# A change to a kernel

A Trainium2 kernel in raw Bass for eight cores. Each change is traced through the code before it is run; then its result is given, and at the end why.

## The inputs

From the reference program:

~~~python
D_MODEL = 1024
BATCH = 1
SEQ = 1024
DEPTH = 2
CONV_WIDTH = 5
NORM_EPS = 1e-5
SSD_HEADS = 16
SSD_HEAD_DIM = 64
SSD_INNER = SSD_HEADS * SSD_HEAD_DIM
SSD_STATE = 128
SSD_GROUPS = 2
SSD_CHUNK = 128
SSD_CONV_CH = SSD_INNER + 2 * SSD_GROUPS * SSD_STATE
GDN_HEADS = 8
GDN_HEAD_DIM = 128
GDN_INNER = GDN_HEADS * GDN_HEAD_DIM
GDN_CHUNK = 64
GDN_CONV_CH = 3 * GDN_INNER
EVEN_SPLITS = (SSD_INNER, SSD_CONV_CH, 2 * SSD_HEADS, GDN_CONV_CH, GDN_INNER, 2 * GDN_HEADS, 2 * GDN_HEADS)
EVEN_IN_COLS = sum(EVEN_SPLITS)
EVEN_MIX_WIDTH = SSD_INNER + GDN_INNER
ATTN_HEADS = 16
ATTN_KV_HEADS = 4
ATTN_REP = ATTN_HEADS // ATTN_KV_HEADS
ATTN_HEAD_DIM = 64
ATTN_WINDOW = 128
ATTN_BLOCK = ATTN_WINDOW
ATTN_SPLITS = (ATTN_HEADS * ATTN_HEAD_DIM, ATTN_KV_HEADS * ATTN_HEAD_DIM, ATTN_KV_HEADS * ATTN_HEAD_DIM)
ATTN_IN_COLS = sum(ATTN_SPLITS)
D_FF = 4 * D_MODEL
N_EVEN = (DEPTH + 1) // 2
N_ODD = DEPTH // 2
DEEPNORM_ALPHA = (2 * DEPTH) ** 0.25
~~~

The reference program's inputs, by name, type and shape, before any split over the cores:

~~~text
x: float32 [1, 1024, 1024]
even_w_in: float32 [1, 1024, 6720]
ssd_conv_w: float32 [1, 5, 1536]
ssd_conv_b: float32 [1, 1536]
ssd_dt_bias: float32 [1, 2, 16]
ssd_a_log: float32 [1, 2, 16]
ssd_d: float32 [1, 16]
ssd_norm_w: float32 [1, 1024]
gdn_conv_w: float32 [1, 5, 3072]
gdn_dt_bias: float32 [1, 2, 8]
gdn_a_log: float32 [1, 2, 8]
gdn_norm_w: float32 [1, 128]
even_w_out: float32 [1, 2048, 1024]
attn_w_qkv: float32 [1, 1024, 1536]
attn_sink: float32 [1, 16]
attn_w_o: float32 [1, 1024, 1024]
ln_mix_g: float32 [2, 1024]
ln_mix_b: float32 [2, 1024]
mlp_w1: float32 [2, 1024, 4096]
mlp_w2: float32 [2, 4096, 1024]
ln_ffn_g: float32 [2, 1024]
ln_ffn_b: float32 [2, 1024]
~~~

## The kernel

This version passes the check below. Parts that the changes do not touch are left out, as marked.

~~~python
from contextlib import ExitStack
import concourse.bass as bass
import concourse.mybir as mybir
import numpy as np
F32 = mybir.dt.float32
F32R = mybir.dt.float32r
ALU = mybir.AluOpType
ACT = mybir.ActivationFunctionType
AX = mybir.AxisListType.X
CORES = 8
P = 128
S = 1024
D = 1024
# ... lines 14 to 16 left out
WIN = NW * P
KT = D // P
HALF = 512
CONV = 5
PAD = CONV // 2
EPS = 1e-5
ALPHA = 4 ** 0.25
SSD_H, SSD_HD, SSD_G, SSD_N = 16, 64, 2, 128
# ... lines 25 to 35 left out
SLAB = 256
RING = 2
# ... lines 38 to 46 left out
BLK = P + 2 * PAD
WCOLS = WIN + 2 * PAD
TOK = WCOLS + NO * BLK
F_TAKE, F_KEEP, F_LAST, F_OWN, FLAGS = 0, NO, 2 * NO, 2 * NO + 1, 2 * NO + 1 + NW
ATTN_HEADS, ATTN_KV, ATTN_HD = 16, 4, 64
FF = 4 * D
# ... lines 53 to 58 left out
    def sb(self, name, shape, dt=F32):
        return self.ctx.enter_context(self.nc.sbuf_tensor(f"{self.name}_{name}", shape, dt))
    def sem(self, name):
        self.sems.append(self.nc.alloc_semaphore(name=f"{self.name}_{name}"))
        return self.sems[-1]
# ... lines 64 to 69 left out
def product(pe, out, wh, wl, xh, xl, first=True, last=True):
    pe.matmul(out, wh, xh, start=first, stop=False)
    pe.matmul(out, wh, xl, start=False, stop=False)
    return pe.matmul(out, wl, xh, start=False, stop=last)
def phase_masks(nc, A, mem):
    masks = {"le": (1, -1, 0), "gt": (-1, 1, -1), "ge": (-1, 1, 0), "lt": (1, -1, -1)}
    with ExitStack() as ctx:
# ... lines 77 to 80 left out
        with nc.Block() as block:
            @block.sync
            def _(sp):
# ... lines 84 to 86 left out
            def _(pool):
# ... lines 88 to 98 left out
def token_cols(c):
    first = PAD + c * P if c < NW else WCOLS + (c - NW) * BLK + PAD
    return slice(first, first + P)
class Tile:
    def __init__(self, n, slab, half, name, col, turn):
        self.n, self.slab, self.half, self.name = n, slab, half, name
# ... lines 105 to 117 left out
    def groups(self):
        half = (TOK - WCOLS) // 2
# ... lines 120 to 122 left out
    for slab, (name, col) in enumerate(IN_SLABS):
# ... lines 124 to 127 left out
def phase_in(nc, A, mem):
    ps, ident, flags = mem["ps"], mem["ident"], mem["flags"]
# ... lines 130 to 140 left out
    with ExitStack() as ctx:
        ph = Phase(nc, ctx, "in")
        sb, sem = ph.sb, ph.sem
        xh, xl = sb("xh", [P, KT, TOK], F32R), sb("xl", [P, KT, TOK], F32R)
        raw = sb("raw", [P, RING, KT * SLAB])
        wh, wl = sb("wh", [P, RING, KT * SLAB], F32R), sb("wl", [P, RING, KT * SLAB], F32R)
# ... lines 147 to 164 left out
        s_xl = sem("xl_done")
# ... lines 166 to 174 left out
        s_sum = sem("sum")
# ... lines 176 to 178 left out
        s_wh = sem("wh_done")
# ... lines 180 to 196 left out
        PIECE = KT * SLAB // 4
# ... lines 198 to 217 left out
        with nc.Block() as block:
            @block.sync
            def _(sp):
# ... lines 221 to 247 left out
            def _(pool):
# ... lines 249 to 251 left out
            def _(pe):
                def narrow_products():
                    pe.wait_ge(s_wl, split_count(NARROW_AT))
                    for c in (0, *range(NW, NT)):
# ... lines 256 to 258 left out
                        first = token_cols(c).start
# ... lines 260 to 335 left out
            def _(act):
# ... lines 337 to 343 left out
                def high(j):
# ... lines 345 to 374 left out
                def evacuate(t):
# ... lines 376 to 390 left out
                    ins = act.activation(out[:, 0:WCOLS], ps[:, b, 0:WCOLS], ACT.Copy)
                    if t.full:
                        ins = act.activation(out[:, WCOLS:].rearrange("p (g n) -> p g n", g=2),
# ... lines 394 to 398 left out
                    ins = act.activation(acc[:, 0:WIN], out[:, PAD:PAD + WIN], ACT.Copy, scale=tap)
                    if t.full:
                        ins = act.activation(acc[:, WIN:].rearrange("p (i n) -> p i n", n=P),
# ... lines 402 to 476 left out
            def _(dve):
# ... lines 478 to 484 left out
                def low(j):
# ... lines 486 to 491 left out
                def done(ins):
                    nonlocal n
                    n += 1
                    ins.then_inc(s_nv, 1)
                    dve.wait_ge(s_nv, n)
# ... lines 497 to 521 left out
                def convolve(t):
# ... lines 523 to 530 left out
                    for j in [j for j in range(CONV) if j != PAD]:
                        for v in when:
                            out = acc[:, 0:WIN] if v == 0 else sums[:, v - 1, :]
                            src = buf[:, j:j + WIN] if v == 0 else outside[:, v - 1, j:j + P]
                            if when[v]:
                                dve.wait_ge(s_tap, when[v])
                            ins = dve.scalar_tensor_tensor(out=out, in0=src, scalar=weight(v, j), in1=out, op0=ALU.mult,
# ... lines 538 to 568 left out
def phase_ssd(nc, A, mem):
    ps, flags, y = mem["ps"], mem["flags"], mem["mix"]
    W = SSD_H * SSD_HD
    GW = W // SSD_G
# ... lines 573 to 576 left out
    with ExitStack() as ctx:
        ph = Phase(nc, ctx, "sd")
        sb, sem = ph.sb, ph.sem
# ... lines 580 to 640 left out
        def cols(name, t, d, g=None):
# ... lines 642 to 645 left out
        with nc.Block() as block:
            @block.sync
            def _(sp):
# ... lines 649 to 662 left out
            def _(pool):
# ... lines 664 to 697 left out
            def _(pe):
# ... lines 699 to 797 left out
            def _(act):
# ... lines 799 to 838 left out
            def _(dve):
# ... lines 840 to 936 left out
def phase_gdn(nc, A, mem):
    ps, ident, flags, mix = mem["ps"], mem["ident"], mem["flags"], mem["mix"]
    B = 32
# ... lines 940 to 946 left out
    GRAMS = ((0, 1), (2, 3), (4, 5, 6, 7))
# ... lines 948 to 951 left out
    with ExitStack() as ctx:
        ph = Phase(nc, ctx, "gd")
        sb, sem = ph.sb, ph.sem
# ... lines 955 to 962 left out
        near, far = (mix[:, n, 0:D].rearrange("p (u i) -> p u i", i=P) for n in range(2)), mix[:, 2, 0:D]
        near = tuple(near)
        far = far.rearrange("p (u i) -> p u i", i=P)
        low, inv = sb("low", [P, 2, B, B]), sb("inv", [P, 2, B, B])
# ... lines 967 to 972 left out
        rest = mem["xt1"][:, 2 * NT * P + 256:].rearrange("p (n i) -> p n i", i=P)
# ... lines 974 to 1001 left out
        s_pxt, s_xt = two("pxt"), two("xt_done")
# ... lines 1003 to 1055 left out
        def half(a, at):
# ... lines 1057 to 1067 left out
        with nc.Block() as block:
            @block.sync
            def _(sp):
# ... lines 1071 to 1134 left out
            def _(pool):
# ... lines 1136 to 1154 left out
            def _(pe):
# ... lines 1156 to 1295 left out
            def _(act):
# ... lines 1297 to 1363 left out
                def scan(p):
# ... lines 1365 to 1370 left out
                    def window_values(s, j):
# ... lines 1372 to 1374 left out
                        for d in range(2):
                            t, c = way(j, d), 2 * p + s + d * GDN_H
                            src = ps[:, leave_bank(s), 2 * d * P:(2 * d + 1) * P]
# ... lines 1378 to 1387 left out
            def _(dve):
# ... lines 1389 to 1405 left out
                def prepare(h):
                    r, g, p, s = h % KEEP, h % 2, h // 2, h % 2
                    def masked(m):
# ... lines 1409 to 1413 left out
                        near = [t for t in GRAMS[m] if t < NW]
# ... lines 1415 to 1479 left out
                def scan(p):
# ... lines 1481 to 1487 left out
                    def outside_update(s, i):
# ... lines 1489 to 1494 left out
                        else:
                            dve.wait_ge(s_run[s], NO * p + i)
                            dve.scalar_tensor_tensor(out=run[:, s, :], in0=run[:, s, :],
                                                     scalar=column("etot", NW + i, H0 + 2 * p + s),
                                                     in1=part, op0=ALU.mult, op1=ALU.add).then_inc(s_run[s], 1)
                    def outside_take(s, i):
# ... lines 1501 to 1507 left out
                        else:
                            dve.wait_ge(s_take[s], (NO + 1) * p + i)
                            dve.scalar_tensor_tensor(out=forward, in0=run[:, s, :], scalar=flag, in1=forward, op0=ALU.mult,
                                                     op1=ALU.add).then_inc(s_take[s], 1)
# ... lines 1512 to 1537 left out
                    def window_from_state(s, j):
                        for d in range(2):
                            t = way(j, d)
                            c = 2 * p + s + d * GDN_H
                            out, src = out_tile(s, t), ps[:, enter_bank(s), (2 * d + 1) * P:(2 * d + 2) * P]
                            output_after(s, j, d)
                            if (j, d) in BEFORE:
                                dve.scalar_tensor_tensor(out=out, in0=src, scalar=einq[:, t, c:c + 1], in1=out, op0=ALU.mult,
                                                         op1=ALU.add).then_inc(s_o[s], 1)
                            else:
                                dve.tensor_scalar(out, src, einq[:, t, c:c + 1], None, ALU.mult).then_inc(s_o[s], 1)
                    def window_update(s, j):
                        dve.wait_ge(s_c[s], NW * p + j + 1)
                        if j < NW - 1:
                            for d in range(2):
# ... lines 1553 to 1556 left out
                                dve.scalar_tensor_tensor(out=to, in0=to, scalar=column("etot", way(j, d), c),
                                                         in1=ps[:, leave_bank(s), 2 * d * P:(2 * d + 1) * P], op0=ALU.mult,
                                                         op1=ALU.add).then_inc(s_st[s], 1)
                    def window_output(s, j):
                        for d in range(2):
# ... lines 1562 to 1564 left out
                            dve.scalar_tensor_tensor(out=out, in0=ps[:, leave_bank(s), (2 * d + 1) * P:(2 * d + 2) * P],
                                                     scalar=rn[:, 2 * p + s, NT + t:NT + t + 1], in1=out, op0=ALU.mult,
                                                     op1=ALU.add).then_inc(s_o[s], 1)
# ... lines 1568 to 1574 left out
class LayerNorm:
# ... lines 1576 to 1587 left out
    def add(self, dve, t, residual, product):
        dve.scalar_tensor_tensor(out=self.acc[:, t, :], in0=residual, scalar=ALPHA, in1=product.rearrange("p b n -> p (b n)"),
                                 op0=ALU.mult, op1=ALU.add).then_inc(self.s_sum, 1)
    def moments(self, dve, t):
        dve.wait_ge(self.s_sum, t + 1)
        for half in range(2):
            dve.bn_stats(self.stats[:, t, half, :], self.acc[:, t, half * HALF:(half + 1) * HALF]).then_inc(self.s_sta, 1)
# ... lines 1595 to 1612 left out
    def plus_shift(self, pool, t):
        pool.wait_ge(self.s_gain, t + 1)
        pool.tensor_tensor(self.acc[:, t, :], self.acc[:, t, :], self.shift[:, :], ALU.add).then_inc(self.s_done, 1)
OUT_SLABS = 2 * D // (2 * P)
PAIRS = FF // (2 * P)
def layer0_jobs():
    jobs = [("out", s) for s in range(OUT_SLABS)] + [("w1", 0)]
# ... lines 1620 to 1622 left out
def phase_layer0(nc, A, mem):
    ps, ident, mix, flags = mem["ps"], mem["ident"], mem["mix"], mem["flags"]
    xt1, xown, xown_t = mem["xt1"][:, :].rearrange("p (k t) -> p k t", k=KT), mem["xown"], \
        mem["xown_t"][:, :].rearrange("p (k t) -> p k t", k=KT)
    MK = 2 * D // P
    SIZE = 2 * D
    RAW = 3
    SPLITS = 3
    GROUPS = 4 * NW
    jobs = layer0_jobs()
    with ExitStack() as ctx:
        ph = Phase(nc, ctx, "l0")
        sb, sem = ph.sb, ph.sem
        raw = sb("raw", [P, RAW, SIZE])
        wh, wl = sb("wh", [P, SPLITS, SIZE], F32R), sb("wl", [P, SPLITS, SIZE], F32R)
# ... lines 1638 to 1644 left out
        pos, sqr = (mem[n][:, 0:2 * WIN].rearrange("p (f t) -> p f t", f=2) for n in ("xown_t", "xown"))
        hh, hl = sb("hh", [P, 2, 2, WIN], F32R), sb("hl", [P, 2, 2, WIN], F32R)
# ... lines 1647 to 1650 left out
        s_raw = [sem(f"raw{n}") for n in range(RAW)]
        s_wh = sem("wh_done")
        s_wl = sem("wl_done")
        s_used = sem("used")
# ... lines 1655 to 1665 left out
        s_hi = sem("hi")
        s_lo = sem("lo")
        s_res = sem("res")
        s_par = sem("par")
        s_xturn = sem("xturn")
        s_xhi = sem("xhi")
        s_xlo = sem("xlo")
        s_m1 = sem("m1")
# ... lines 1674 to 1676 left out
        s_hl = sem("hl_done")
# ... lines 1678 to 1685 left out
        def wait_used(eng, n):
            kind, s = jobs[n]
            if kind == "w1":
                eng.wait_ge(s_m1, 2 * s + 2)
            else:
                eng.wait_ge(s_used, sum(k != "w1" for k, _ in jobs[:n + 1]))
        def wait_block(eng, n, t):
            if t < NW - 1:
                eng.wait_ge(s_block, (0 if jobs[n][0] == "out" else NW - 1) + t + 1)
            else:
                wait_used(eng, n)
        def banks(b):
            return ps[:, b:b + 2, :].rearrange("p b (k c) -> p (b k) c", c=P)
        with nc.Block() as block:
            @block.sync
            def _(sp):
                def load(n):
                    kind, s = jobs[n]
                    if n >= RAW:
                        sp.wait_ge(s_wl, n - RAW + 1)
                    sp.dma_start(raw[:, n % RAW], A[{"out": "w_out", "w1": "w1_0", "w2": "w2_0"}[kind]][s]
                                 ).then_inc(s_raw[n % RAW], 16)
                sp.dma_start(gw[:, :], A["gdn_norm_w"].partition_broadcast(P)).then_inc(s_gw, 16)
                load(0)
                for t in range(NW):
                    sp.dma_start(gate[:, t, :], A["scr"][t * P:(t + 1) * P, SCR["gate"]:SCR["gate"] + D]).then_inc(s_gate, 16)
# ... lines 1712 to 1726 left out
                sp.dma_start(mem["w_k"][:, :], A["w_kv"][0][:, 0:L1_SIZE // 2]).then_inc(s_wk, 16)
                sp.wait_ge(s_wk, 16)
            @block.gpsimd
            def _(pool):
                pool.memset(eps[:, :], EPS).then_inc(s_eps, 1)
                def split(n):
                    pool.wait_ge(s_wh, n + 1)
                    pool.tensor_tensor(wl[:, n % SPLITS], raw[:, n % RAW], wh[:, n % SPLITS].bitcast(F32), ALU.subtract
                                       ).then_inc(s_wl, 1)
                def gated(t):
# ... lines 1737 to 1743 left out
                    pool.tensor_tensor(g, g, mix[:, t, D:], ALU.mult).then_inc(s_gated, 1)
# ... lines 1745 to 1762 left out
            def _(pe):
# ... lines 1764 to 1773 left out
                def rows_times(n, first, last, hi, lo):
                    for t in range(NW):
                        for half in range(2):
                            for k in range(2):
                                w = slice(k * D + half * HALF, k * D + (half + 1) * HALF)
                                ins = product(pe, ps[:, 2 * t + half, :], hi(k, t), lo(k, t), wh[:, n % SPLITS, w], wl[:, n % SPLITS, w],
                                              first and k == 0, last and k == 1)
                        if last and t < NW - 1:
                            ins.then_inc(s_block, 1)
                    ins.then_inc(s_used, 1)
# ... lines 1784 to 1788 left out
                def hidden(n, s):
                    pe.wait_ge(s_wl, n + 1)
                    for f in range(2):
                        e = 2 * s + f
                        if s == 0:
                            pe.wait_ge(s_xlo, NW)
                        else:
                            pe.wait_ge(s_pos, e - 1)
                        for k in range(KT):
                            w = slice(k * 2 * P + f * P, k * 2 * P + (f + 1) * P)
                            ins = product(pe, ps[:, 6 + f, 0:WIN], wh[:, n % SPLITS, w], wl[:, n % SPLITS, w], xh[:, k, :], xl[:, k, :],
                                          k == 0, k == KT - 1)
                        ins.then_inc(s_m1, 1)
                def second(n, s):
                    pe.wait_ge(s_wl, n + 1)
                    pe.wait_ge(s_hl, 2 * s + 2)
                    rows_times(n, s == 0, s == PAIRS - 1, lambda k, t: hh[:, s % 2, k, t * P:(t + 1) * P],
                               lambda k, t: hl[:, s % 2, k, t * P:(t + 1) * P])
                for G in range(2 * NW):
                    turn(G)
                for n, (kind, s) in enumerate(jobs):
                    if kind == "out":
# ... lines 1811 to 1814 left out
                        if s == OUT_SLABS - 1:
                            for t in range(NW):
# ... lines 1817 to 1821 left out
                                last.then_inc(s_xturn, 1)
# ... lines 1823 to 1838 left out
            def _(act):
                def square(t):
                    if t >= 1:
                        act.wait_ge(s_osum, t)
                    act.activation(osq[:, :], mix[:, t, D:], ACT.Square).then_inc(s_osq, 1)
# ... lines 1844 to 1847 left out
                def high(G):
                    quarter, t = divmod(G, NW)
                    act.wait_ge(s_turn, G + 1)
                    act.activation(mh[:, 4 * quarter:4 * quarter + 4, t * P:(t + 1) * P],
                                   ps[:, 6 + G % 2, :].rearrange("p (k c) -> p k c", c=P), ACT.Copy).then_inc(s_hi, 1)
                def split(n):
                    if n >= len(jobs):
                        return
                    act.wait_ge(s_raw[n % RAW], 16 * (n // RAW + 1))
                    if n >= SPLITS:
                        wait_used(act, n - SPLITS)
                    act.activation(wh[:, n % SPLITS], raw[:, n % RAW], ACT.Copy).then_inc(s_wh, 1)
# ... lines 1860 to 1880 left out
                for t in range(NW):
                    act.wait_ge(s_xturn, t + 1)
                    act.activation(xh[:, :, t * P:(t + 1) * P], banks(6), ACT.Copy).then_inc(s_xhi, 1)
                def relu(e):
                    act.wait_ge(s_m1, e + 1)
                    if e >= 2:
                        act.wait_ge(s_sqr, e - 1)
                    act.activation(pos[:, e % 2, :], ps[:, 6 + e % 2, 0:WIN], ACT.Relu).then_inc(s_pos, 1)
                def high_hidden(e):
                    s, f = divmod(e, 2)
                    act.wait_ge(s_sqr, e + 1)
                    if s >= 2:
                        wait_used(act, jobs.index(("w2", s - 2)))
                    act.activation(hh[:, s % 2, f, :], sqr[:, f, :], ACT.Copy).then_inc(s_hh, 1)
# ... lines 1895 to 1906 left out
                for t in range(NW):
                    act.wait_ge(s_yturn, t + 1)
                    act.activation(xt1[:, :, t * P:(t + 1) * P], banks(6), ACT.Copy).then_inc(s_yt, 1)
                act.wait_ge(s_oturn, 1)
                act.activation(xown_t[:, :, :], banks(0), ACT.Copy).then_inc(s_ot, 1)
# ... lines 1912 to 1914 left out
            def _(dve):
                def low(G):
                    quarter, t = divmod(G, NW)
                    out = (slice(None), slice(4 * quarter, 4 * quarter + 4), slice(t * P, (t + 1) * P))
                    dve.wait_ge(s_hi, G + 1)
                    dve.tensor_tensor(ml[out], ps[:, 6 + G % 2, :].rearrange("p (k c) -> p k c", c=P),
                                      mh[out].bitcast(F32), ALU.subtract).then_inc(s_lo, 1)
                for G in range(2 * NW):
                    low(G)
                for t in range(NW):
                    dve.wait_ge(s_osq, t + 1)
                    dve.tensor_reduce(sums[:, t, :], by_head(osq[:, :]), AX, ALU.add).then_inc(s_osum, 1)
# ... lines 1927 to 1929 left out
                for t in range(NW):
                    dve.wait_ge(s_rec, t + 1)
                    dve.wait_ge(s_gated, 2 * t + 2)
                    dve.tensor_tensor(by_head(mix[:, t, D:]), by_head(gate[:, t, :]),
                                      rec[:, t, :].unsqueeze(2).broadcast_to([P, GDN_H, GDN_D]), ALU.mult).then_inc(s_rows, 1)
                for G in range(2 * NW, GROUPS):
                    low(G)
                dve.wait_ge(s_res, 16)
                dve.wait_ge(s_par, 32)
                for t in range(NW):
                    wait_block(dve, OUT_SLABS - 1, t)
                    ln1.add(dve, t, res[:, t, :], ps[:, 2 * t:2 * t + 2, :])
# ... lines 1942 to 1946 left out
                for t in range(NW):
                    out = (slice(None), slice(None), slice(t * P, (t + 1) * P))
                    dve.wait_ge(s_xhi, t + 1)
                    dve.tensor_tensor(xl[out], banks(6), xh[out].bitcast(F32), ALU.subtract).then_inc(s_xlo, 1)
                def low_hidden(e):
                    s, f = divmod(e, 2)
                    dve.wait_ge(s_hh, e + 1)
                    dve.tensor_tensor(hl[:, s % 2, f, :], sqr[:, f, :], hh[:, s % 2, f, :].bitcast(F32), ALU.subtract
                                      ).then_inc(s_hl, 1)
                for e in range(2 * PAIRS):
                    f = e % 2
                    dve.wait_ge(s_pos, e + 1)
                    if e >= 2:
                        dve.wait_ge(s_hl, e - 1)
                    dve.tensor_tensor(sqr[:, f, :], pos[:, f, :], pos[:, f, :], ALU.mult).then_inc(s_sqr, 1)
                    if e >= 1:
                        low_hidden(e - 1)
                low_hidden(2 * PAIRS - 1)
                dve.wait_ge(s_par, 64)
                dve.wait_ge(ln1.s_done, NW)
                for t in range(NW):
                    wait_block(dve, len(jobs) - 1, t)
                    ln2.add(dve, t, acc[:, t, :], ps[:, 2 * t:2 * t + 2, :])
# ... lines 1970 to 1974 left out
                for t in range(NW):
# ... lines 1976 to 1979 left out
                    else:
                        dve.wait_ge(s_own, t)
                        dve.scalar_tensor_tensor(out=xown[:, :], in0=acc[:, t, :], scalar=own, in1=xown[:, :], op0=ALU.mult,
                                                 op1=ALU.add).then_inc(s_own, 1)
                dve.wait_ge(s_own, NW)
L1_SIZE = 4 * D
L1_PARTS = FF // HALF
def layer1_jobs():
    jobs = [("kv", 0), ("q", 0), ("q", 1), ("o", 0), ("o", 1), ("w1", 0)]
# ... lines 1989 to 1994 stand in the diff
        mem["xown_t"][:, :].rearrange("p (k t) -> p k t", k=KT)
    HEADS, KV, HD = ATTN_HEADS, ATTN_KV, ATTN_HD
# ... lines 1997 to 2028 stand in the diff
        s_rel = sem("rel")
        s_near = sem("near_done")
        s_proj = sem("proj")
        s_in = sem("in")
        s_s = sem("s")
        s_bias = sem("bias")
        s_max = sem("max")
        s_exp = sem("exp")
# ... lines 2037 to 2040 left out
        s_o = sem("o")
        s_row = sem("row_done")
        s_aturn = sem("aturn")
        s_at = sem("at_done")
        s_xturn = sem("xturn")
        s_xt = sem("xt_done")
        s_m1 = sem("m1")
        s_pos = sem("pos_done")
        s_h = sem("h_done")
# ... lines 2050 to 2084 stand in the diff
            @block.gpsimd
            def _(pool):
                pool.memset(eps[:, :], EPS).then_inc(s_eps, 1)
                pool.iota(near[:, :], pattern=[[-1, WIN]], base=0, channel_multiplier=1,
# ... lines 2089 to 2115 stand in the diff
                    if g == 0:
                        pe.wait_ge(s_in, 6)
                    else:
                        pe.wait_ge(s_in, 7)
                        pe.wait_ge(s_bias, REP * g)
                    half = slice((g % 2) * HD, (g % 2 + 1) * HD)
                    for r in range(REP):
                        last = pe.matmul(ps[:, r, 0:WIN], qt[half, 4 * (g // 2) + r, :], kt[half, g // 2, :],
                                         start=True, stop=True)
                    last.then_inc(s_s, 1)
                def turn(g):
                    pe.wait_ge(s_exp, REP * (g + 1))
                    for b in range(NW):
# ... lines 2129 to 2131 left out
                        for r in range(REP):
                            last = pe.transpose(ps[:, 4 + c % 2, r * P:(r + 1) * P], prob[:, g % 2, r, b * P:(b + 1) * P],
# ... lines 2134 to 2146 left out
                queries(1)
                for g in range(KV):
                    if g + 1 < KV:
                        scores(g + 1)
                    turn(g)
                    values(g)
                for half in range(2):
                    pe.wait_ge(s_row, 2 * half + 2)
                    for k in range(4):
# ... lines 2156 to 2208 stand in the diff
                    act.wait_ge(s_proj, f + 1)
                    act.activation(kt[:, f, :], ps[:, f, 0:WIN], ACT.Copy).then_inc(s_in, 1)
                for t in range(NW):
                    act.wait_ge(s_proj, 3 + t)
                    act.activation(vt[:, t, :], ps[:, 2 + t, 0:GW], ACT.Copy).then_inc(s_in, 1)
                for s in range(2):
                    act.wait_ge(s_proj, 6 + s)
                    act.activation(qt[:, 4 * s:4 * s + 4, :], ps[:, 5 + s, :].rearrange("p (j q) -> p j q", j=4), ACT.Copy,
                                   scale=HD ** -0.5).then_inc(s_in, 1)
                def exponentials(g):
                    act.wait_ge(s_max, 4 * g + 3)
                    for r in range(REP):
                        act.activation(prob[:, g % 2, r, :], prob[:, g % 2, r, :], ACT.Exp, bias=ntop[:, g, r:r + 1],
                                       accum_out=den[:, g, r:r + 1]).then_inc(s_exp, 1)
                    act.wait_ge(s_max, 4 * g + 4)
                    act.activation(esink[:, g], lift[:, g], ACT.Exp).then_inc(s_es, 1)
                def turned_out(g):
                    for b in range(NW):
                        c = g * NW + b
                        act.wait_ge(s_pt, c + 1)
# ... lines 2229 to 2262 stand in the diff
            def _(dve):
                n = 0
                def done(ins):
                    nonlocal n
                    n += 1
                    ins.then_inc(s_near, 1)
                    dve.wait_ge(s_near, n)
                done(dve.tensor_scalar(shift[:, 0:1], flags[:, F_OWN + 1:F_OWN + 2], float(P), None, ALU.mult))
                done(dve.tensor_scalar(shift[:, 1:2], flags[:, F_OWN + 2:F_OWN + 3], float(2 * P), None, ALU.mult))
# ... lines 2272 to 2281 stand in the diff
                    dve.wait_ge(s_s, g + 1)
                    if g >= 2:
                        dve.wait_ge(s_pt, NW * (g - 1))
                    for r in range(REP):
                        k = g * REP + r
                        dve.scalar_tensor_tensor(out=prob[:, g % 2, r, :], in0=near[:, :], scalar=slope[:, k:k + 1],
                                                 in1=ps[:, r, 0:WIN], op0=ALU.mult, op1=ALU.add).then_inc(s_bias, 1)
                    dve.wait_ge(s_bias, REP * (g + 1))
                    dve.tensor_reduce(top[:, g], prob[:, g % 2], AX, ALU.max).then_inc(s_max, 1)
# ... lines 2291 to 2294 left out
                    dve.tensor_tensor(lift[:, g], sink[:, heads], top[:, g], ALU.subtract).then_inc(s_max, 1)
                def output(g):
                    dve.wait_ge(s_es, g + 1)
                    dve.wait_ge(s_exp, REP * (g + 1))
                    dve.tensor_tensor(rec[:, g], den[:, g], esink[:, g], ALU.add).then_inc(s_den, 1)
                    dve.wait_ge(s_den, 2 * g + 1)
                    dve.reciprocal(rec[:, g], rec[:, g]).then_inc(s_den, 1)
                    dve.wait_ge(s_den, 2 * g + 2)
                    dve.wait_ge(s_o, g + 1)
                    dve.tensor_tensor(ao[:, g * GW:(g + 1) * GW].rearrange("p (r d) -> p r d", r=REP),
                                      ps[:, 6, 0:GW].rearrange("p (r d) -> p r d", r=REP),
                                      rec[:, g].unsqueeze(2).broadcast_to([P, REP, HD]), ALU.mult).then_inc(s_row, 1)
                softmax(0)
                for g in range(KV):
# ... lines 2309 to 2327 stand in the diff
                ln2.scale(dve, 0)
                ln2.times_gain(dve, 0)
                ln2.plus_shift(dve, 0)
def build(nc, A, out):
    Phase.used = []
    with ExitStack() as ctx:
        s_out = nc.alloc_semaphore(name="out_stored")
        mem = {"s_out": s_out, "ps": ctx.enter_context(nc.psum_tensor("ps", [P, 8, HALF], F32))}
# ... lines 2336 to 2340 left out
        for name, shape in (("scr", (S, SCR_COLS)), ("scr_t", (2 * SSD_G * P, WIN)),
                            ("kt", (GDN_H * P, S)), ("qt", (GDN_H * P, WIN)), ("ys", (P, NW, D)), ("fall", (GDN_H, (NT + NW) * P))):
            A[name] = nc.dram_tensor(name, shape, F32, kind="Internal").ap()
        for name, shape in (("xt1", [P, KT * WIN]), ("xown", [P, D]), ("xown_t", [P, KT * P])):
            keep(ctx, name, shape)
        with ExitStack() as part:
# ... lines 2347 to 2353 left out
            keep(part, "mix", [P, NW, 2 * D])
            phase_ssd(nc, A, mem)
            phase_gdn(nc, A, mem)
            keep(part, "w_k", [P, L1_SIZE // 2])
            phase_layer0(nc, A, mem)
            phase_layer1(nc, A, mem, out)
def layout(c, a):
    first = min(max(c - 1, 0), NT - NW)
    x = a["x"][0]
    padded = np.concatenate([np.zeros((PAD, D), x.dtype), x, np.zeros((PAD, D), x.dtype)])
    outside = [(b, 0) for b in range(first)] + [(b, 1) for b in range(NT - 1, first + NW - 1, -1)]
    rows = [padded[first * P:first * P + WCOLS]]
# ... lines 2366 to 2369 left out
    def cols(name, direction):
        n = SSD_H if name == "dt" else GDN_H
        return w[:, :, COL[name] + direction * n:COL[name] + (direction + 1) * n]
    narrow = [cols(n, d) for n in ("dt", "a", "b") for d in range(2)]
    narrow += [cols(n, d) for b, d in outside for n in ("dt", "a", "b")]
# ... lines 2375 to 2382 left out
    if first > 0:
        flags[F_TAKE + first - 1] = 1
    for i in range(NO):
        flags[F_KEEP + i] = i != first
    flags[F_LAST] = first < NO
    flags[F_OWN + c - first] = 1
    return {
        "xt": np.concatenate(rows).T, "xw": x[first * P:first * P + WIN], "flags": flags,
# ... lines 2391 to 2394 left out
def shared(a):
# ... lines 2396 to 2399 left out
    def rows(m, tiles):
        return m.reshape(-1, tiles, P, D).transpose(0, 2, 1, 3).reshape(-1, P, tiles * D)
# ... lines 2402 to 2432 left out
~~~

## The check

Each version is built for the chip and then run in the instruction-level simulator with its race detector on. The run must end, and the outputs must be finite and agree with the reference within bounds. A version can fail by a data race, a semaphore race, a deadlock, NaN or inf, wrong values, a read of memory that it has not written, or a refusal by the build. The simulator fills memory that was never written with NaN and refuses most reads of bytes that still belong to an earlier tile.

## Change 1, to the kernel above

~~~diff
--- before.py
+++ after.py
@@ -1989,6 +1989,8 @@
     for s in range(1, L1_PARTS):
         jobs += [("w1", s), ("w2", s - 1)]
     return jobs + [("w2", L1_PARTS - 1)]
+def layer1_pieces():
+    return [(kind, s, half) for kind, s in layer1_jobs() for half in range(2) if (kind, half) != ("kv", 0)]
 def phase_layer1(nc, A, mem, out):
     ps, ident, flags = mem["ps"], mem["ident"], mem["flags"]
     xt1, xown, xown_t = mem["xt1"][:, :].rearrange("p (k t) -> p k t", k=KT), mem["xown"], \
@@ -1997,32 +1999,46 @@
     REP = HEADS // KV
     GW = REP * HD
     FAR = -1e30
-    RW = 6
+    PIECE = L1_SIZE // 2
+    RAW, SPLITS = 7, 4
     jobs = layer1_jobs()
+    pieces = layer1_pieces()
+    WHOLE = sum(kind in ("kv", "q") for kind, _, _ in pieces)
+    BY_POOL = (0, 1, 2, 3, 4, 5, 7) + tuple(range(8, len(pieces) - WHOLE, 4))
     with ExitStack() as ctx:
         ph = Phase(nc, ctx, "l1")
         sb, sem = ph.sb, ph.sem
-        w = sb("w", [P, RW, L1_SIZE])
+        w = sb("w", [P, RAW - 1, PIECE])
+        wh, wl = sb("wh", [P, SPLITS, PIECE], F32R), sb("wl", [P, SPLITS, PIECE], F32R)
         kt, qt = sb("kt", [P, 2, WIN]), sb("qt", [P, HEADS // 2, P])
         vt = sb("vt", [P, NW, GW])
-        near, away, far = sb("near", [P, WIN]), sb("away", [P, WIN]), sb("far", [P, WIN])
+        near = sb("near", [P, WIN])
         shift = sb("shift", [P, 2])
         slope, sink = sb("slope", [P, HEADS]), sb("sink", [P, HEADS])
         prob = sb("prob", [P, 2, REP, WIN])
+        away, far = prob[:, 1, 0, :], prob[:, 1, 1, :]
         pt = sb("pt", [P, NW, REP * P])
         top, ntop, lift, esink, den, rec = (sb(n, [P, KV, REP]) for n in ("top", "ntop", "lift", "esink", "den", "rec"))
-        ao, ao_t = sb("ao", [P, D]), sb("ao_t", [P, KT, P])
+        ao = mem["xt1"][:, 2 * D:3 * D]
+        aoh, aol = sb("aoh", [P, KT, P], F32R), sb("aol", [P, KT, P], F32R)
         mix = mem["mix"]
         x2, y = mix[:, 2:3, 0:D], mix[:, 2:3, D:]
         par = [mix[:, t, half * D:(half + 1) * D] for t in range(2) for half in range(2)]
-        x2_t = sb("x2_t", [P, KT, P])
-        pos, h = (mem["w_k"][:, n * D:(n + 1) * D].rearrange("p (f c) -> p f c", f=2) for n in range(2))
-        h_t = ao[:, :].rearrange("p (f k c) -> p f k c", f=2, k=HALF // P)
+        x2h, x2l = sb("x2h", [P, KT, P], F32R), sb("x2l", [P, KT, P], F32R)
+        pos, h = (mem["xt1"][:, n * D:(n + 1) * D].rearrange("p (f c) -> p f c", f=2) for n in range(2))
+        hh, hl = (a[:, :, :].rearrange("p (f k) c -> p f k c", f=2) for a in (aoh, aol))
         eps = sb("eps", [P, 1])
         ln1 = LayerNorm(ph, "ln1", x2, 1, par[0], par[1], eps[:, 0:1])
         ln2 = LayerNorm(ph, "ln2", y, 1, par[2], par[3], eps[:, 0:1])
-        s_w = [sem(f"w{n}") for n in range(RW)]
+        s_w = [sem(f"w{n}") for n in range(RAW)]
         s_used = sem("used")
+        s_w1 = sem("w1_half")
+        s_wh = sem("wh_done")
+        s_wl_pool = sem("wl_pool")
+        s_wl_dve = sem("wl_dve")
+        s_al = sem("al_done")
+        s_xl = sem("xl_done")
+        s_hl = sem("hl_done")
         s_sink = sem("sink")
         s_par = sem("par")
         s_eps = sem("eps")
@@ -2050,35 +2066,52 @@
         s_hturn = sem("hturn")
         s_ht = sem("ht_done")
         s_out = mem["s_out"]
-        def wait_used(eng, n):
-            kind, s = jobs[n]
+        def slot(m):
+            return mem["w_k"][:, :] if m % RAW == RAW - 1 else w[:, m % RAW, :]
+        def wait_raw(eng, m):
+            eng.wait_ge(s_w[m % RAW], 16 * (m // RAW + 1))
+        def wait_used(eng, m):
+            kind, s, half = pieces[m]
             if kind in ("kv", "q"):
                 eng.wait_ge(s_proj, 2 + NW if kind == "kv" else 2 + NW + s + 1)
             elif kind == "w1":
-                eng.wait_ge(s_m1, s + 1)
+                eng.wait_ge((s_w1, s_m1)[half], s + 1)
             else:
-                eng.wait_ge(s_used, sum(k in ("o", "w2") for k, _ in jobs[:n + 1]))
+                eng.wait_ge(s_used, sum(k in ("o", "w2") for k, _, _ in pieces[:m + 1]))
+        def wait_free(eng, m):
+            (wait_used if m < WHOLE else wait_split)(eng, m)
+        def wait_split(eng, m):
+            j = m - WHOLE
+            if j in BY_POOL:
+                eng.wait_ge(s_wl_pool, BY_POOL.index(j) + 1)
+            else:
+                eng.wait_ge(s_wl_dve, j + 1 - sum(i < j for i in BY_POOL))
+        def rest(eng, j, done):
+            m = WHOLE + j
+            eng.wait_ge(s_wh, j + 1)
+            eng.tensor_tensor(wl[:, j % SPLITS], slot(m), wh[:, j % SPLITS].bitcast(F32), ALU.subtract).then_inc(done, 1)
         def banks(b):
             return ps[:, b:b + 2, :].rearrange("p b (k c) -> p (b k) c", c=P)
         with nc.Block() as block:
             @block.sync
             def _(sp):
-                def load(n):
-                    kind, s = jobs[n]
-                    if n >= RW:
-                        wait_used(sp, n - RW)
+                def load(m):
+                    kind, s, half = pieces[m]
+                    if m == RAW - 1:
+                        sp.wait_ge(s_proj, 2)
+                    elif m >= RAW:
+                        wait_free(sp, m - RAW)
                     src = {"kv": "w_kv", "q": "w_q", "o": "w_o", "w1": "w1_1", "w2": "w2_1"}[kind]
-                    cols = slice(L1_SIZE // 2 if kind == "kv" else 0, L1_SIZE)
-                    sp.dma_start(w[:, n % RW, cols], A[src][s][:, cols]).then_inc(s_w[n % RW], 16)
-                load(0)
-                load(1)
+                    sp.dma_start(slot(m), A[src][s][:, half * PIECE:(half + 1) * PIECE]).then_inc(s_w[m % RAW], 16)
+                for m in range(3):
+                    load(m)
                 sp.dma_start(sink[:, :], A["attn_sink"].partition_broadcast(P)).then_inc(s_sink, 16)
-                for n in range(2, RW):
-                    load(n)
+                for m in range(3, RAW):
+                    load(m)
                 for b, a in zip(par, ("ln_mix_g1", "ln_mix_b1", "ln_ffn_g1", "ln_ffn_b1")):
                     sp.dma_start(b[:, :], A[a].partition_broadcast(P)).then_inc(s_par, 16)
-                for n in range(RW, len(jobs)):
-                    load(n)
+                for m in range(RAW, len(pieces)):
+                    load(m)
                 sp.wait_ge(ln2.s_done, 1)
                 sp.dma_start(out, y[:, 0, :]).then_inc(s_out, 16)
                 sp.wait_ge(s_out, 16)
@@ -2089,27 +2122,29 @@
                           allow_small_or_imprecise_dtypes=True).then_inc(s_rel, 1)
                 for k in range(HEADS):
                     pool.memset(slope[:, k:k + 1], 2.0 ** (-8.0 * (k + 1) / HEADS)).then_inc(s_rel, 1)
+                for j in BY_POOL:
+                    rest(pool, j, s_wl_pool)
             @block.tensor
             def _(pe):
-                def slab(n):
-                    pe.wait_ge(s_w[n % RW], 16 * (n // RW + 1))
-                    return w[:, n % RW, :]
                 for f in range(2):
                     for k in range(KT):
                         last = pe.matmul(ps[:, f, 0:WIN], mem["w_k"][:, k * GW + f * P:k * GW + (f + 1) * P], xt1[:, k, :],
                                          start=k == 0, stop=k == KT - 1)
                     last.then_inc(s_proj, 1)
-                kv = slab(0)
+                wait_raw(pe, 0)
+                kv = slot(0)
                 for t in range(NW):
                     for k in range(KT):
                         last = pe.matmul(ps[:, 2 + t, 0:GW], xt1[:, k, t * P:(t + 1) * P],
-                                         kv[:, (KT + k) * GW:(KT + k + 1) * GW], start=k == 0, stop=k == KT - 1)
+                                         kv[:, k * GW:(k + 1) * GW], start=k == 0, stop=k == KT - 1)
                     last.then_inc(s_proj, 1)
                 def queries(s):
-                    q = slab(1 + s)
+                    for half in range(2):
+                        wait_raw(pe, 1 + 2 * s + half)
                     for j in range(4):
                         for k in range(KT):
-                            last = pe.matmul(ps[:, 5 + s, j * P:(j + 1) * P], q[:, k * HALF + j * P:k * HALF + (j + 1) * P],
+                            half, c = divmod(k * HALF + j * P, PIECE)
+                            last = pe.matmul(ps[:, 5 + s, j * P:(j + 1) * P], slot(1 + 2 * s + half)[:, c:c + P],
                                              xown_t[:, k, :], start=k == 0, stop=k == KT - 1)
                     last.then_inc(s_proj, 1)
                 def scores(g):
@@ -2156,53 +2191,58 @@
                         c = (4 * half + k) * P
                         last = pe.transpose(ps[:, 4 + half, k * P:(k + 1) * P], ao[:, c:c + P], ident[:, :])
                     last.then_inc(s_aturn, 1)
+                def rows_times(kind, s, bank, hi, lo, first, last):
+                    for half in range(2):
+                        m = pieces.index((kind, s, half))
+                        wait_split(pe, m)
+                        high, low = wh[:, (m - WHOLE) % SPLITS], wl[:, (m - WHOLE) % SPLITS]
+                        for k in range(2):
+                            for n in range(2):
+                                c = slice(k * D + n * HALF, k * D + (n + 1) * HALF)
+                                ins = product(pe, ps[:, bank + n, :], hi[:, 2 * half + k, :], lo[:, 2 * half + k, :], high[:, c], low[:, c],
+                                              first and half == 0 and k == 0, last and half == 1 and k == 1)
+                        ins.then_inc(s_used, 1)
                 for s in range(2):
-                    o = slab(3 + s)
-                    pe.wait_ge(s_at, s + 1)
-                    for k in range(4):
-                        for half in range(2):
-                            last = pe.matmul(ps[:, half, :], ao_t[:, 4 * s + k, :],
-                                             o[:, k * D + half * HALF:k * D + (half + 1) * HALF],
-                                             start=s == 0 and k == 0, stop=s == 1 and k == 3)
-                    last.then_inc(s_used, 1)
+                    pe.wait_ge(s_al, s + 1)
+                    rows_times("o", s, 0, aoh[:, 4 * s:4 * s + 4, :], aol[:, 4 * s:4 * s + 4, :], s == 0, s == 1)
                 pe.wait_ge(ln1.s_done, 1)
                 for k in range(KT):
                     last = pe.transpose(banks(6)[:, k, :], x2[:, 0, k * P:(k + 1) * P], ident[:, :])
-                last.then_inc(s_xturn, 1)
-                pe.wait_ge(s_xt, 1)
+                    if k % 4 == 3:
+                        last.then_inc(s_xturn, 1)
                 def turn_hidden(s):
                     pe.wait_ge(s_h, s + 1)
                     if s >= 2:
-                        pe.wait_ge(s_ht, s - 1)
+                        pe.wait_ge(s_hl, s - 1)
                     for k in range(4):
                         last = pe.transpose(ps[:, 6 + s % 2, k * P:(k + 1) * P], h[:, s % 2, k * P:(k + 1) * P], ident[:, :])
                     last.then_inc(s_hturn, 1)
-                def hidden(n, s):
-                    w1 = slab(n)
+                def hidden(s):
                     if s >= 2:
                         pe.wait_ge(s_pos, s - 1)
-                    for k in range(KT):
-                        if k == KT // 2 and s >= 1:
-                            turn_hidden(s - 1)
-                        last = pe.matmul(ps[:, 4 + s % 2, :], x2_t[:, k, :], w1[:, k * HALF:(k + 1) * HALF],
-                                         start=k == 0, stop=k == KT - 1)
-                    last.then_inc(s_m1, 1)
-                def second(n, s):
-                    w2 = slab(n)
+                    for half in range(2):
+                        m = pieces.index(("w1", s, half))
+                        wait_split(pe, m)
+                        high, low = wh[:, (m - WHOLE) % SPLITS], wl[:, (m - WHOLE) % SPLITS]
+                        for k in range(4):
+                            if s == 0 and k == 0:
+                                pe.wait_ge(s_xl, half + 1)
+                            if half == 0 and k == 2 and s >= 1:
+                                turn_hidden(s - 1)
+                            c = slice(k * HALF, (k + 1) * HALF)
+                            last = product(pe, ps[:, 4 + s % 2, :], x2h[:, 4 * half + k, :], x2l[:, 4 * half + k, :], high[:, c], low[:, c],
+                                           half == 0 and k == 0, half == 1 and k == 3)
+                        last.then_inc((s_w1, s_m1)[half], 1)
+                def second(s):
                     if s == L1_PARTS - 1:
                         turn_hidden(s)
-                    pe.wait_ge(s_ht, s + 1)
-                    for k in range(4):
-                        for half in range(2):
-                            last = pe.matmul(ps[:, 2 + half, :], h_t[:, s % 2, k, :],
-                                             w2[:, k * D + half * HALF:k * D + (half + 1) * HALF],
-                                             start=s == 0 and k == 0, stop=s == L1_PARTS - 1 and k == 3)
-                    last.then_inc(s_used, 1)
-                for n, (kind, s) in enumerate(jobs):
+                    pe.wait_ge(s_hl, s + 1)
+                    rows_times("w2", s, 2, hh[:, s % 2], hl[:, s % 2], s == 0, s == L1_PARTS - 1)
+                for kind, s in jobs:
                     if kind == "w1":
-                        hidden(n, s)
+                        hidden(s)
                     if kind == "w2":
-                        second(n, s)
+                        second(s)
             @block.scalar
             def _(act):
                 for f in range(2):
@@ -2229,34 +2269,52 @@
                         if g >= 1:
                             act.wait_ge(s_o, g)
                         act.activation(pt[:, b, :], ps[:, 4 + c % 2, :], ACT.Copy).then_inc(s_pe, 1)
+                def split(j):
+                    m = WHOLE + j
+                    if m >= len(pieces):
+                        return
+                    wait_raw(act, m)
+                    if j >= SPLITS:
+                        wait_used(act, m - SPLITS)
+                    act.activation(wh[:, j % SPLITS], slot(m), ACT.Copy).then_inc(s_wh, 1)
                 exponentials(0)
                 for g in range(KV):
                     turned_out(g)
                     if g + 1 < KV:
                         exponentials(g + 1)
+                    split(g)
+                split(4)
                 for half in range(2):
                     act.wait_ge(s_aturn, half + 1)
-                    act.activation(ao_t[:, 4 * half:4 * half + 4, :], ps[:, 4 + half, :].rearrange("p (k c) -> p k c", c=P),
+                    act.activation(aoh[:, 4 * half:4 * half + 4, :], ps[:, 4 + half, :].rearrange("p (k c) -> p k c", c=P),
                                    ACT.Copy).then_inc(s_at, 1)
+                for j in range(5, 8):
+                    split(j)
                 act.wait_ge(s_eps, 1)
                 ln1.deviation(act, 0)
                 ln1.normalize(act, 0)
-                act.wait_ge(s_xturn, 1)
-                act.activation(x2_t[:, :, :], banks(6), ACT.Copy).then_inc(s_xt, 1)
+                for half in range(2):
+                    act.wait_ge(s_xturn, half + 1)
+                    act.activation(x2h[:, 4 * half:4 * half + 4, :], ps[:, 6 + half, :].rearrange("p (k c) -> p k c", c=P),
+                                   ACT.Copy).then_inc(s_xt, 1)
+                split(8)
                 def relu(s):
                     act.wait_ge(s_m1, s + 1)
                     if s >= 2:
                         act.wait_ge(s_h, s - 1)
                     act.activation(pos[:, s % 2, :], ps[:, 4 + s % 2, :], ACT.Relu).then_inc(s_pos, 1)
-                relu(0)
                 for s in range(L1_PARTS):
+                    relu(s)
+                    if s >= 1:
+                        split(4 * s + 8)
+                    split(4 * s + 9)
+                    split(4 * s + 10)
                     act.wait_ge(s_hturn, s + 1)
                     if s >= 2:
-                        wait_used(act, jobs.index(("w2", s - 2)))
-                    act.activation(h_t[:, s % 2], ps[:, 6 + s % 2, :].rearrange("p (k c) -> p k c", c=P), ACT.Copy
+                        wait_used(act, pieces.index(("w2", s - 2, 1)))
+                    act.activation(hh[:, s % 2], ps[:, 6 + s % 2, :].rearrange("p (k c) -> p k c", c=P), ACT.Copy
                                    ).then_inc(s_ht, 1)
-                    if s + 1 < L1_PARTS:
-                        relu(s + 1)
+                    split(4 * s + 11)
                 ln2.deviation(act, 0)
                 ln2.normalize(act, 0)
             @block.vector
@@ -2272,10 +2330,10 @@
                 done(dve.tensor_tensor(shift[:, 0:1], shift[:, 0:1], shift[:, 1:2], ALU.add))
                 dve.wait_ge(s_rel, HEADS + 1)
                 done(dve.tensor_scalar(near[:, :], near[:, :], shift[:, 0:1], None, ALU.add))
-                done(dve.scalar_tensor_tensor(out=away[:, :], in0=near[:, :], scalar=-1.0, in1=near[:, :], op0=ALU.mult,
+                done(dve.scalar_tensor_tensor(out=away, in0=near[:, :], scalar=-1.0, in1=near[:, :], op0=ALU.mult,
                                               op1=ALU.min))
-                done(dve.tensor_scalar(far[:, :], away[:, :], float(-P), FAR, ALU.is_lt, ALU.mult))
-                done(dve.tensor_tensor(near[:, :], away[:, :], far[:, :], ALU.add))
+                done(dve.tensor_scalar(far, away, float(-P), FAR, ALU.is_lt, ALU.mult))
+                done(dve.tensor_tensor(near[:, :], away, far, ALU.add))
                 dve.wait_ge(s_sink, 16)
                 def softmax(g):
                     heads = slice(g * REP, (g + 1) * REP)
@@ -2309,19 +2367,44 @@
                     if g + 1 < KV:
                         softmax(g + 1)
                     output(g)
-                wait_used(dve, jobs.index(("o", 1)))
+                def low_rows(half):
+                    k = slice(4 * half, 4 * half + 4)
+                    dve.wait_ge(s_at, half + 1)
+                    dve.tensor_tensor(aol[:, k, :], ps[:, 4 + half, :].rearrange("p (k c) -> p k c", c=P), aoh[:, k, :].bitcast(F32),
+                                      ALU.subtract).then_inc(s_al, 1)
+                def low_x(half):
+                    k = slice(4 * half, 4 * half + 4)
+                    dve.wait_ge(s_xt, half + 1)
+                    dve.tensor_tensor(x2l[:, k, :], ps[:, 6 + half, :].rearrange("p (k c) -> p k c", c=P), x2h[:, k, :].bitcast(F32),
+                                      ALU.subtract).then_inc(s_xl, 1)
+                def low_hidden(s):
+                    dve.wait_ge(s_ht, s + 1)
+                    dve.tensor_tensor(hl[:, s % 2], ps[:, 6 + s % 2, :].rearrange("p (k c) -> p k c", c=P), hh[:, s % 2].bitcast(F32),
+                                      ALU.subtract).then_inc(s_hl, 1)
+                low_rows(0)
+                low_rows(1)
+                rest(dve, 6, s_wl_dve)
+                wait_used(dve, pieces.index(("o", 1, 1)))
                 ln1.add(dve, 0, xown[:, :], ps[:, 0:2, :])
                 ln1.moments(dve, 0)
                 ln1.scale(dve, 0)
                 dve.wait_ge(s_par, 4 * 16)
                 ln1.times_gain(dve, 0)
                 ln1.plus_shift(dve, 0)
+                low_x(0)
+                low_x(1)
                 for s in range(L1_PARTS):
                     dve.wait_ge(s_pos, s + 1)
                     if s >= 2:
                         dve.wait_ge(s_hturn, s - 1)
                     dve.tensor_tensor(h[:, s % 2, :], pos[:, s % 2, :], pos[:, s % 2, :], ALU.mult).then_inc(s_h, 1)
-                wait_used(dve, len(jobs) - 1)
+                    for j in range(4 * s + 9, 4 * s + 11):
+                        if WHOLE + j < len(pieces):
+                            rest(dve, j, s_wl_dve)
+                    low_hidden(s)
+                    if WHOLE + 4 * s + 11 < len(pieces):
+                        rest(dve, 4 * s + 11, s_wl_dve)
+                wait_used(dve, len(pieces) - 1)
                 dve.wait_ge(ln1.s_done, 1)
                 ln2.add(dve, 0, x2[:, 0, :], ps[:, 2:4, :])
                 ln2.moments(dve, 0)
~~~

### Trace

1. The diff in order, all in layer 1.
   - `layer1_pieces` lists half slabs, without ("kv", 0).
   - Buffers: `w` becomes 6 slots of PIECE, with `w_k` as slot 6. `wh`, `wl`, `aoh`, `aol`, `x2h`, `x2l` are added. `away`/`far` move into `prob`; `ao`, `pos`, `h` move into `xt1`; `hh`/`hl` alias `aoh`/`aol`.
   - Semaphores `s_w1`, `s_wh`, `s_wl_pool`, `s_wl_dve`, `s_al`, `s_xl`, `s_hl` are added.
   - Helpers: `slot`, `wait_raw`, `wait_used`, `wait_free`, `wait_split`, `rest`.
   - SP loads pieces; Pool computes the `BY_POOL` remainders.
   - PE: `rows_times`, `hidden`, `second` use three-term products in banks 0–7.
   - ACT: `split(j)` calls are placed among the existing work.
   - DVE: `low_rows`, `low_x`, `low_hidden` and the other remainders.

2. Piece numbering. `L1_PARTS` = 4096/512 = 8, so there are 5 + 2·8 = 21 jobs and 41 pieces. m = 0 is kv half 1, m = 1..4 are q, and `WHOLE` = 5. Split pieces are j = 0..35: j 0..3 are o, 4..5 w1(0), 6..7 w1(1), 8..9 w2(0), ending with 34..35 for w2(7). `BY_POOL` is 0–5, 7, then 8, 12, ..., 32. DVE's `rest` calls give 6, then 9, 10, 11, then 13, 14, 15, ending 33, 34, 35. `wait_split(6)` asks 7 − 6 = 1 and `wait_split(9)` asks 10 − 8 = 2. Every j has one producer, and the counts follow issue order.

3. Raw ring. Does slot 6 overwrite `w_k` too early? `load(6)` has `sp.wait_ge(s_proj, 2)`, which follows both key projections, the printed readers of `w_k`. `load(7)` waits for piece 0 through `s_proj` >= 5. `load(12)` reuses slot 5 after `s_wl_pool` >= 1; that remainder follows `s_wh`, so both readers have finished. `wait_raw` at m = 6 wants 16 and at m = 13 wants 32, matching one DMA per turn. Closed.

4. Moved buffers. `xt1` holds 8·384 = 3072 columns; `pos` takes 0..1023, `h` 1024..2047, `ao` 2048..3071. Can `ao` overwrite `xt1` while projections read it? DVE's `output(0)` waits for `s_o` >= 1, on PE after the projections, and scores(0) waits for `s_in` >= 6, which ACT raised behind `s_proj`. The Trainium skill's TensorE page says MATMULs complete in program order. Closed. `away` and `far` sit in `prob[:, 1]`, first written otherwise in `softmax(1)`; `done` waits after each step, so this closes too.

5. Space. The persistent tensors visible are `xt1` 12288, `xown` 4096, `xown_t` 4096, `mix` 24576, `w_k` 8192: 53248 bytes. The phase adds `w`/`wh`/`wl` 114688, `kt` 3072, `qt` 4096, `vt` 3072, `near` 1536, `prob` 12288, `pt` 6144, the four operand buffers 16384. The sum is 214528 before small tensors. The Trainium skill's SBUF page gives 229376 active bytes and about 208 KiB (212992) with a DMA scratch reserved. The sum is inside the first and 1536 bytes past the second. The lines that set up the builder are left out, so how much is reserved here stays open; a refusal is a real second possibility.

6. PSUM turns. Low reads of banks 4 and 5 raise `s_al`; PE waits for `s_al` >= 2 in the second o job before `hidden(0)` writes bank 4. x2 turns fill bank 6, then 7, with `s_xturn` after k = 3 and 7, so ACT reads bank 6 while PE writes bank 7. `low_x` raises `s_xl`, waited for in `hidden(0)` before `turn_hidden(0)` reuses bank 6. For s >= 2 `turn_hidden` waits for `s_hl` >= s − 1. The accumulation starts are one per bank per group. Nothing remains open in the banks.

7. Aliased operands. `hh[0]` overwrites `aoh` only after `s_hturn` >= 1, and PE reaches that turn after every o product and after `ln1.s_done`. `hh[s % 2]` for s >= 2 waits for w2(s − 2) half 1. The F32R views match layer 0's forms: an F32R output with a bitcast F32 input. Legal.

8. ACT order against the split ring. `SPLITS` is 4 and `ATTN_KV` is 4, so the loop over g performs `split(0)` to `split(3)`, filling `wh` slots 0..3 without a free wait. The next line is `split(4)`, before the loop that copies `aoh`. Does it need anything that ACT itself has yet to give? For j = 4, m = 9, and 9 < 41 so there is no early return. `wait_raw(act, 9)` needs slot 2 filled, which follows `s_proj` >= 6: available. Then `if j >= SPLITS: wait_used(act, m - SPLITS)` calls `wait_used` for piece 5, which is ("o", 0, 0). Its kind reaches the else branch: `s_used` >= number of o/w2 pieces in `pieces[:6]`, that is 1.

9. Who raises `s_used`? Only `ins.then_inc(s_used, 1)` in `rows_times`. The first such call is on PE after `pe.wait_ge(s_al, 1)`. `s_al` is raised only by DVE's `low_rows`, and `low_rows(0)` waits for `s_at` >= 1. `s_at` is raised only by ACT's `aoh` copy, which stands after `split(4)`. ACT executes its waits in program order, so this copy is never issued while `split(4)` waits. The ring is ACT `split(4)` → `s_used` 1 → PE → `s_al` 1 → DVE → `s_at` 1 → ACT. No increment from outside enters it: `s_used` stays 0 on every schedule.

10. Could the index be off so that `split(4)` wants an earlier piece? pieces[0] = kv half 1, [1..4] = q, [5] = o0 half 0; the first q piece is not a split piece. A wait on `s_proj` would have passed, but index 5 is o. Later splits are better placed: `split(5)` to `split(7)` stand after the `aoh` copies and wait for `s_used` 2..4, which PE could then give.

11. Weighing. The ring, the moved buffers and the banks hold. The closed cycle at `split(4)` stops ACT, PE and DVE on every schedule once the kernel runs. A space refusal would come earlier, but it rests on an unprinted reserve. The forecast is a deadlock in layer 1, with ACT waiting for `s_used` to reach 1.

Verdict before the run: it deadlocks (chance of passing: 3 in 100).

### Result

The version deadlocked.

~~~text
DeadlockException: Deadlock detected!
simulate(): machine quiescent with 27 timeline(s) still parked — deadlock:
  core 0 I-13195: parked on SemWait { wait: SyncWait { sync_type: semaphore, id: 178, ant_name: Some("l1_wl_pool"), wait_mode: sem_ge_imm, wait_value: Some(5), wait_reg: None }, receive_overhead_ns: 0 }
  core 0 I-13276: parked on SemWait { wait: SyncWait { sync_type: semaphore, id: 177, ant_name: Some("l1_wh_done"), wait_mode: sem_ge_imm, wait_value: Some(5), wait_reg: None }, receive_overhead_ns: 35 }
  core 0 I-13557: parked on SemWait { wait: SyncWait { sync_type: semaphore, id: 180, ant_name: Some("l1_al_done"), wait_mode: sem_ge_imm, wait_value: Some(1), wait_reg: None }, receive_overhead_ns: 12 }
  core 0 I-14184: parked on SemWait { wait: SyncWait { sync_type: semaphore, id: 175, ant_name: Some("l1_used"), wait_mode: sem_ge_imm, wait_value: Some(1), wait_reg: None }, receive_overhead_ns: 8 }
[cut]
~~~

## Trying a fix

Steps 8 and 9 found it. ACT's `split(4)` is parked on `l1_used` 1, PE on `l1_al_done` 1, Pool's `rest` for j = 4 on `l1_wh_done` 5, SP's `load(16)` on `l1_wl_pool` 5. The message is cut before the rest. `split(4)` must follow the `aoh` copies.

~~~diff
--- before.py
+++ after.py
@@ -2284,10 +2284,9 @@
                         exponentials(g + 1)
                     split(g)
-                split(4)
                 for half in range(2):
                     act.wait_ge(s_aturn, half + 1)
                     act.activation(aoh[:, 4 * half:4 * half + 4, :], ps[:, 4 + half, :].rearrange("p (k c) -> p k c", c=P),
                                    ACT.Copy).then_inc(s_at, 1)
-                for j in range(5, 8):
+                for j in range(4, 8):
                     split(j)
                 act.wait_ge(s_eps, 1)
~~~

Both `aoh` copies now need only `s_aturn`, so DVE raises `s_al` and PE raises `s_used` 1 to 4 for splits 4 to 7. Later, `split(10)` needs `s_w1` 2, whose turn needs `s_h` 1, already reachable after `relu(0)`; the same order holds through j = 35. No count or byte changes, and the build was accepted. A race or a wrong value that the deadlock hid in the later half of the layer is the remaining risk. Chance of passing: 88 in 100.

The patched version passed the check.

The run confirms that moving `split(4)` behind both `aoh` copies lets every wait be met, and the check found no later fault; the patched version was not run on a chip. The patch cures the fault: the `s_used` 1 that `split(4)` needs cannot come before the first copy, and ACT now issues that copy first. By the code, `split(4)` could also stand between the two copies; no run tested that.

## Why change 1 failed

A wait holds every later instruction of its engine, so ACT has to issue a copy before it waits for what that copy enables. The rule comes from the code. Before the change, ACT had no weight splits: PE read `w` directly, and the wait for a reused slot stood on SP in `load`, which owes PE no operand copy.

A chip would hang too, since these are semaphore waits in the program itself.

The trace in hindsight. The forecast was right. Steps 8 and 9 decided it, and both hold. Two slips do not bear on it: step 1 puts the three-term products in banks 0–7, but `rows_times` and `hidden` write banks 0–5, and banks 6 and 7 take transposes; step 2 writes `wait_split(6)` and `wait_split(9)` for j = 6 and 9, while the function's argument is m, here 11 and 14. The failing run settles step 5's doubt: the program was built and ran, so the 214528-byte sum was not refused. Step 11 names ACT, PE and DVE; the message also shows Pool and SP parked downstream. The patched version passed, which bears out what steps 3, 4, 6 and 7 closed about the raw ring, the moved buffers, the banks and the aliased operands.

To carry over. When a producer engine refills a ring of slots ahead of its other work, check that the wait freeing the reused slot does not depend on an instruction that the same engine issues later.
